# A change to a kernel

A Trainium2 kernel in Tile for eight cores. Each change is traced through the code before it is run; then its result is given, and at the end why.

## The inputs

From the reference program:

~~~python
D_MODEL = 2048
BATCH = 1
SEQ = 256
DEPTH = 1
HEAD_DIM = 64
N_NSA_HEADS = D_MODEL // (2 * HEAD_DIM)
N_NSA_KV = N_NSA_HEADS // 4
NSA_HPG = N_NSA_HEADS // N_NSA_KV
N_SB_HEADS = D_MODEL // (4 * HEAD_DIM)
N_FOX_HEADS = D_MODEL // (4 * HEAD_DIM)
MIX_WIDTH = (N_NSA_HEADS + N_SB_HEADS + N_FOX_HEADS) * HEAD_DIM
CMP_LEN = 32
CMP_STRIDE = 16
SLC_LEN = 64
SLC_TOPK = 8
WINDOW = 512
Q_BLOCK = 128
N_GROUPS = 4
EXPERTS_PER_GROUP = 4
N_EXPERTS = N_GROUPS * EXPERTS_PER_GROUP
INNER_TOPK = 2
D_FF_EXPERT = D_MODEL // 8
ALPHA = (2 * DEPTH) ** 0.25
BETA_INIT = (8 * DEPTH) ** -0.25
EPS = 1e-5
NEG_BIG = -1e30
SEL_BONUS = 1e6
NSA_Q_W = N_NSA_HEADS * HEAD_DIM
NSA_KV_W = N_NSA_KV * HEAD_DIM
SB_W = N_SB_HEADS * HEAD_DIM
FOX_W = N_FOX_HEADS * HEAD_DIM
PROJ_SIZES = (NSA_Q_W, NSA_KV_W, NSA_KV_W, NSA_KV_W, NSA_KV_W, NSA_KV_W, NSA_KV_W, 3 * N_NSA_HEADS, SB_W, SB_W, SB_W, FOX_W, FOX_W, FOX_W, N_FOX_HEADS)
V_PARTS = (2, 4, 6, 10, 13)
F32 = jnp.float32
~~~

The reference program's inputs, by name, type and shape, before any split over the cores:

~~~text
x: bfloat16 [1, 256, 2048]
w_in: bfloat16 [1, 2048, 5688]
cmp_pos_k: bfloat16 [1, 32, 64]
cmp_w1_k: bfloat16 [1, 32, 64, 64]
cmp_w2_k: bfloat16 [1, 64, 64]
cmp_pos_v: bfloat16 [1, 32, 64]
cmp_w1_v: bfloat16 [1, 32, 64, 64]
cmp_w2_v: bfloat16 [1, 64, 64]
fox_forget_bias: bfloat16 [1, 8]
norm_nsa: bfloat16 [1, 1024]
norm_sb: bfloat16 [1, 512]
norm_fox: bfloat16 [1, 512]
w_out: bfloat16 [1, 2048, 2048]
ln1_g: bfloat16 [1, 2048]
ln1_b: bfloat16 [1, 2048]
router_group_w: bfloat16 [1, 2048, 4]
router_group_b: bfloat16 [1, 4]
router_expert_w: bfloat16 [1, 2048, 16]
router_expert_b: bfloat16 [1, 16]
expert_w_gate: bfloat16 [1, 16, 2048, 256]
expert_w_up: bfloat16 [1, 16, 2048, 256]
expert_w_down: bfloat16 [1, 16, 256, 2048]
ln2_g: bfloat16 [1, 2048]
ln2_b: bfloat16 [1, 2048]
~~~

## The kernel

This version passes the check below.

~~~python
import contextlib
import numpy as np
import ml_dtypes
from concourse import mybir, bass
BF = mybir.dt.bfloat16
F32 = mybir.dt.float32
ACT = mybir.ActivationFunctionType
ALU = mybir.AluOpType
AX = mybir.AxisListType
GROUP = [list(range(8))]
ALPHA = 2.0 ** 0.25
EPS = 1e-5
NEG = -1e30
CORES = ("core_a", "core_b", "hbm")
C_NQ, C_CK, C_CV, C_SK, C_SV, C_WK, C_WV, C_NG = 0, 1024, 1280, 1536, 1792, 2048, 2304, 2560
C_SBQ, C_SBK, C_SBV, C_FQ, C_FK, C_FV, C_FF = 2608, 3120, 3632, 4144, 4656, 5168, 5680
def input_shard_spec():
    return {
        "w_out": (None, None, CORES),
        "fox_forget_bias": (None, CORES),
        "norm_sb": (None, CORES),
        "norm_fox": (None, CORES),
        "expert_w_gate": (None, CORES, None, None),
        "expert_w_up": (None, CORES, None, None),
        "expert_w_down": (None, None, None, CORES),
    }
def _consts():
    p = np.arange(128)
    ident = np.eye(128)
    causal = np.where(p[None, :] > p[:, None], NEG, 0.0)
    strict_t = np.where(p[:, None] >= p[None, :], NEG, 0.0)
    u = (p[:, None] <= p[None, :]).astype(np.float64)
    nl = -(p[:, None] >= p[None, :]).astype(np.float64)
    t = np.arange(256).reshape(2, 128).T
    n = np.arange(16)
    cmask = np.where(16 * n[None, None, :] + 31 > t[:, :, None], NEG, 0.0)
    valid = 0.5 * (t >= 31)
    ak = np.zeros((128, 256))
    ak[:3] = np.arange(256)[None, :]
    ae = np.zeros((128, 16))
    ae[:3] = (16 * n + 31)[None, :]
    ae[:3, 15] = 0
    iota1 = np.tile(np.arange(1, 129)[None, :], (128, 1))
    cb = np.concatenate([ident, causal, strict_t, u, nl, cmask.reshape(128, 32), iota1, valid], axis=1)
    aug = np.concatenate([ak[:3], ae[:3]], axis=1)
    sl = np.zeros((8, 3, 1024), dtype=np.float64)
    own = np.zeros((8, 34))
    for c in range(8):
        for h in range(4):
            s = float(np.float32(2.0 ** (-8.0 * (4 * (c // 2) + h + 1) / 16)))
            for i in range(3):
                hi = float(np.asarray(s).astype(ml_dtypes.bfloat16))
                sl[c, i, h * 256:(h + 1) * 256] = hi
                s -= hi
        for e in range(2):
            own[c, e * 16 + 2 * c + e] = 1.0
        own[c, 32] = 1 - c % 2
        own[c, 33] = c % 2
    return cb.astype(ml_dtypes.bfloat16), aug.astype(ml_dtypes.bfloat16), sl.astype(ml_dtypes.bfloat16), own.astype(np.float32)
def kernel(tc, ins, outs):
    nc = tc.nc
    cb_np, aug_np, sl_np, own_np = _consts()
    aug_d = nc.inline_tensor(aug_np, name="aug")
    cb_d = nc.inline_tensor(cb_np, name="cb")
    sl_d = nc.inline_tensor(sl_np, name="slopes")
    own_d = nc.inline_tensor(own_np, name="ownm")
    V, S, T, G = nc.vector, nc.scalar, nc.tensor, nc.gpsimd
    D = nc.sync
    w_in = ins["w_in"][0].rearrange("(k p) c -> p k c", p=128)
    x_d = ins["x"][0]
    S.preload_act_table_set("natural_log_exp_and_others")
    pid = nc.sync.partition_id()
    grp = pid // 2
    par = pid % 2
    with contextlib.ExitStack() as st:
        pool = st.enter_context(tc.sbuf_pool(name="sb", bufs=1))
        pp = st.enter_context(tc.psum_pool(name="ps", bufs=2))
        st.enter_context(tc.manual_schedule(engines={mybir.EngineType.PE, mybir.EngineType.DVE, mybir.EngineType.Activation, mybir.EngineType.Pool, mybir.EngineType.SP}))
        def sb(shape, dt, name, tag=None):
            return pool.tile(shape, dt, name=name, tag=tag or name)
        def ps(shape, dt, tag):
            return pp.tile(shape, dt, name=tag, tag=tag)
        xs = sb([128, 2, 2048], BF, "xs", "big0")
        cb = sb([128, cb_np.shape[1]], BF, "cb")
        x_v = x_d.rearrange("(t p) c -> p t c", p=128)
        D.dma_start(out=xs[:, :, 0:1024], in_=x_v[:, :, 0:1024])
        D.dma_start(out=cb[:, 0:128], in_=cb_d[:, 0:128])
        ident = cb[:, 0:128]
        causal = cb[:, 128:256]
        strict_t = cb[:, 256:384]
        cmask = cb[:, 640:672]
        iota1 = cb[:, 672:800]
        ub = cb[:, 384:512]
        cf = sb([128, 256], F32, "cf")
        u1 = sb([128, 256], BF, "u1")
        none_t = sb([128, 128], BF, "none")
        onesb = sb([128, 128], BF, "onesb")
        zb = sb([128, 512], BF, "zb")
        V.memset(zb[:], 0.0)
        def warm(n, N=256):
            wt = ps([128, 512], F32, "pp")
            for _ in range(n):
                T.matmul(wt[:, 0:N], zb[:, 0:128], zb[:, 0:N], start=True, stop=True)
        warm(18)
        validf = sb([128, 2], F32, "validf")
        epst = sb([128, 1], F32, "epst")
        hTv = sb([64, 4, 32], BF, "hTv")
        G.memset(hTv[:], 0.0)
        vc = sb([128, 4, 64], BF, "vc")
        G.memset(vc[:], 0.0)
        pc = sb([128, 2, 4, 32], BF, "pc")
        G.memset(pc[:], 0.0)
        G.memset(cf[:, 128:256], 1.0)
        G.memset(u1[:, 128:256], 1.0)
        G.memset(none_t[:], -1.0)
        G.memset(onesb[:], 1.0 / 1024)
        G.memset(epst[:], EPS)
        sgn = sb([2, 1], F32, "sgn")
        G.memset(sgn[:], 1.0)
        G.memset(sgn[0:1, :], -1.0)
        identf, f_one = cf[:, 0:128], cf[:, 128:256]
        b_nl = cb[:, 512:640]
        b_none = none_t[:]
        b_u1 = u1[:]
        def wdma(t_ap, cols, off):
            D.dma_start(out=t_ap, in_=w_in[:, :, bass.ds(off, cols)])
        kT = sb([67, 256], BF, "kT")
        kcT = sb([67, 16], BF, "kcT")
        posr = sb([32, 2, 64], BF, "posr")
        cw2 = sb([64, 2, 64], BF, "cw2")
        ngr = sb([8, 128], BF, "ngr")
        fb = sb([128, 1], BF, "fb")
        ngc = sb([128, 1], BF, "ngc")
        gbr = sb([32, 128], BF, "gbr")
        gpk = sb([128, 2, 16], BF, "gpk")
        rgw = sb([128, 16, 4], BF, "rgw")
        rew = sb([128, 16, 16], BF, "rew")
        ow = sb([128, 2, 20], BF, "ow")
        rb = sb([128, 20], BF, "rb")
        lno = sb([128, 3, 256], BF, "lno")
        gb2 = sb([2, 2048], BF, "gb2")
        G.dma_start(out=kT[64:67, :], in_=aug_d[:, 0:256])
        G.dma_start(out=kcT[64:67, :], in_=aug_d[:, 256:272])
        for i, s in enumerate("kv"):
            G.dma_start(out=posr[:, i, :], in_=ins["cmp_pos_" + s][0])
        G.dma_start(out=gbr[0:16, :], in_=ins["ln1_g"][0].rearrange("(k p) -> k p", p=128))
        G.dma_start(out=gbr[16:32, :], in_=ins["ln1_b"][0].rearrange("(k p) -> k p", p=128))
        G.dma_start(out=ngr[:], in_=ins["norm_nsa"][0].rearrange("(k p) -> k p", p=128))
        w_q = sb([128, 16, 256], BF, "w_q", "wq")
        for half in range(2):
            if half:
                D.dma_start(out=xs[:, :, 1024:2048], in_=x_v[:, :, 1024:2048])
            D.dma_start(out=w_q[:, 8 * half:8 * half + 8], in_=w_in[:, 8 * half:8 * half + 8, bass.ds(C_NQ + grp * 256, 256)])
        D.dma_start(out=cb[:, 128:], in_=cb_d[:, 128:])
        G.tensor_copy(cf[:, 0:128], ident)
        G.tensor_copy(u1[:, 0:128], cb[:, 384:512])
        G.tensor_copy(validf[:], cb[:, 800:802])
        for i, s in enumerate("kv"):
            G.dma_start(out=cw2[:, i, :], in_=ins["cmp_w2_" + s][0])
        G.dma_start(out=rgw[:], in_=ins["router_group_w"][0].rearrange("(p k) c -> p k c", p=128))
        G.dma_start(out=rew[:], in_=ins["router_expert_w"][0].rearrange("(p k) c -> p k c", p=128))
        G.dma_start(out=gpk[:, 0, :], in_=ins["ln1_g"][0].rearrange("(p k) -> p k", p=128))
        G.dma_start(out=gpk[:, 1, :], in_=ins["ln1_b"][0].rearrange("(p k) -> p k", p=128))
        G.dma_start(out=fb[:], in_=ins["fox_forget_bias"][0].partition_broadcast(128))
        G.dma_start(out=ngc[0:64, :], in_=ins["norm_sb"][0].rearrange("(p o) -> p o", o=1))
        G.dma_start(out=ngc[64:128, :], in_=ins["norm_fox"][0].rearrange("(p o) -> p o", o=1))
        w_k = sb([128, 16, 64], BF, "w_k")
        wdma(w_k[:], 64, C_SK + par * 512 + grp * 64)
        qT = sb([67, 4, 256], BF, "qT")
        qF = sb([64, 256], BF, "qF")
        kF = sb([64, 256], BF, "kF")
        def wload2(off0, off1, name, tag):
            t = sb([128, 16, 128], BF, name, tag)
            wdma(t[:, :, 0:64], 64, off0)
            wdma(t[:, :, 64:128], 64, off1)
            return t
        w_c = wload2(C_CK + grp * 64, C_CV + grp * 64, "w_c", "wt0")
        D.dma_start(out=qT[64:67].rearrange("p h t -> p (h t)"), in_=sl_d[bass.ds(pid, 1), :, :].rearrange("a r c -> (a r) c"))
        cw1 = sb([128, 2, 16, 64], BF, "cw1")
        for i, s in enumerate("kv"):
            for half in range(2):
                D.dma_start(out=cw1[half * 64:half * 64 + 64, i, :, :],
                            in_=ins["cmp_w1_" + s][0, half * 16:half * 16 + 16].rearrange("l d e -> d l e"))
        lgo = sb([2, 128], BF, "lgo")
        D.dma_start(out=lgo[:], in_=ins["ln1_g"][0, bass.ds(pid * 256, 256)].rearrange("(j p) -> j p", j=2))
        w_v1 = sb([128, 16, 80], BF, "w_v1")
        wdma(w_v1[:, :, 0:64], 64, C_SV + par * 512 + grp * 64)
        wdma(w_v1[:, :, 64:76], 12, C_NG + grp * 12)
        wdma(w_v1[:, :, 76:77], 1, C_FF + pid)
        own = sb([128, 34], F32, "own")
        D.dma_start(out=own[:], in_=own_d[bass.ds(pid, 1), :].rearrange("a c -> (a c)").partition_broadcast(128))
        w_sb = wload2(C_SBQ + pid * 64, C_SBK + pid * 64, "w_sb", "wt1")
        w_f = wload2(C_FQ + pid * 64, C_FK + pid * 64, "w_f", "wt2")
        D.dma_start(out=ow[:, :, 0:4], in_=ins["router_group_w"][0, bass.ds(pid * 256, 256)].rearrange("(j p) c -> p j c", j=2))
        D.dma_start(out=ow[:, :, 4:20], in_=ins["router_expert_w"][0, bass.ds(pid * 256, 256)].rearrange("(j p) c -> p j c", j=2))
        for i, nm_ in enumerate(("ln1_g", "ln1_b", "ln2_g")):
            D.dma_start(out=lno[:, i, :], in_=ins[nm_][0, bass.ds(pid * 256, 256)].partition_broadcast(128))
        w_v2 = sb([128, 16, 128], BF, "w_v2", "wt3")
        wdma(w_v2[:, :, 0:64], 64, C_SBV + pid * 64)
        wdma(w_v2[:, :, 64:128], 64, C_FV + pid * 64)
        w_o = sb([128, 8, 256], BF, "w_o")
        w_o2 = sb([128, 8, 256], BF, "w_o2")
        wo_d = ins["w_out"][0]
        D.dma_start(out=w_o[:], in_=wo_d[0:1024].rearrange("(r p) c -> p r c", p=128))
        xo = sb([128, 2, 256], BF, "xo")
        D.dma_start(out=xo[:], in_=x_v[:, :, bass.ds(pid * 256, 256)])
        def gate_dma(t_ap, src_ap):
            G.tensor_copy(t_ap, src_ap)
        xT = sb([128, 16, 256], BF, "xT", "big1")
        def xtrans(kq):
            pt = ps([128, 4, 256], BF, "pt")
            for j in range(4):
                k = kq * 4 + j
                for tt in range(2):
                    T.transpose(pt[:, j, tt * 128:(tt + 1) * 128], xs[:, tt, k * 128:(k + 1) * 128], ident)
            V.tensor_copy(xT[:, kq * 4:kq * 4 + 2, :], pt[:, 0:2])
            S.copy(xT[:, kq * 4 + 2:kq * 4 + 4, :], pt[:, 2:4])
        xtrans(0)
        xtrans(1)
        warm(8)
        def projT(w, M=128, c0=0):
            acc = ps([128, 256], F32, "pp")
            for k in range(16):
                T.matmul(acc[0:M, :], w[:, k, c0:c0 + M], xT[:, k, :], start=(k == 0), stop=(k == 15))
            return acc
        def projN(w, c0, N, acc, tts=(0, 1)):
            for tt in tts:
                for k in range(16):
                    T.matmul(acc[:, tt, 0:N], xT[:, k, tt * 128:(tt + 1) * 128], w[:, k, c0:c0 + N], start=(k == 0), stop=(k == 15))
        def projK(w, acc, ks):
            for k in ks:
                T.matmul(acc[:], w[:, k, :], xT[:, k, :], start=(k == 0), stop=(k == 15))
        aq = [ps([128, 256], F32, "pp") for _ in range(2)]
        for half in range(2):
            if half:
                xtrans(2)
                xtrans(3)
            for i in range(2):
                for k in range(8 * half, 8 * half + 8):
                    T.matmul(aq[i][:], w_q[:, k, i * 128:i * 128 + 128], xT[:, k, :], start=(k == 0), stop=(k == 15))
        for i in range(2):
            V.tensor_scalar(qT[0:64, 2 * i], aq[i][0:64], 0.125, None, op0=ALU.mult)
            S.mul(qT[0:64, 2 * i + 1], aq[i][64:128], 0.125)
        a = projT(w_k, 64)
        S.copy(kT[0:64], a[0:64])
        nm = sb([128, 2, 4], F32, "nm")
        rs = sb([128, 2, 4], F32, "rs")
        def score_mm(pr):
            sA = ps([128, 2, 256], F32, "sc")
            sB = ps([128, 2, 128], F32, "sc")
            for h in range(2):
                hh = 2 * pr + h
                T.matmul(sA[:, h, :], qT[:, hh, 128:256], kT[:, :], start=True, stop=False)
                T.matmul(sA[:, h, 128:256], ident, causal, start=False, stop=True)
            for h in range(2):
                hh = 2 * pr + h
                T.matmul(sB[:, h, :], qT[:, hh, 0:128], kT[:, 0:128], start=True, stop=False)
                T.matmul(sB[:, h, :], ident, causal, start=False, stop=True)
            return sA, sB
        def score_max(pr, sA, sB):
            V.reduce_max(nm[:, 1, 2 * pr:2 * pr + 2], sA[:], axis=AX.X, negate=True)
            V.reduce_max(nm[:, 0, 2 * pr:2 * pr + 2], sB[:], axis=AX.X, negate=True)
            return sb([128, 6, 128], BF, f"P{pr}")
        def exp_a(pr, P, sA):
            for h in range(2):
                hh = 2 * pr + h
                S.activation(P[:, 2 + 2 * h:4 + 2 * h, :].rearrange("p a b -> p (a b)"), sA[:, h, :], ACT.Exp, bias=nm[:, 1, hh:hh + 1], accum_out=rs[:, 1, hh:hh + 1])
        def exp_b(pr, P, sB):
            for h in range(2):
                hh = 2 * pr + h
                S.activation(P[:, h, :], sB[:, h, :], ACT.Exp, bias=nm[:, 0, hh:hh + 1], accum_out=rs[:, 0, hh:hh + 1])
        def ptrans(pr, P):
            ptp = ps([128, 6, 128], BF, "pt")
            for i in range(6):
                T.transpose(ptp[:, i, :], P[:, i, :], ident)
            return ptp, sb([128, 6, 128], BF, f"PT{pr}")
        posT = sb([128, 32], F32, "posT")
        pst = ps([128, 32], BF, "pt")
        T.transpose(pst[:], posr[:].rearrange("l i d -> l (i d)"), ident[0:32, 0:32])
        ac = ps([128, 256], F32, "pp")
        projK(w_c, ac, range(0, 6))
        sA0, sB0 = score_mm(0)
        P0 = score_max(0, sA0, sB0)
        exp_a(0, P0, sA0)
        exp_b(0, P0, sB0)
        V.tensor_copy(posT[:], pst[:])
        x2 = sb([128, 2, 16, 16], BF, "x2")
        projK(w_c, ac, range(6, 16))
        av = ac[:].rearrange("p (n l) -> p n l", l=16)
        for i in range(2):
            src = slice(64 * i, 64 * i + 64)
            for half in range(2):
                V.tensor_tensor(x2[64 * half:64 * half + 64, i, 0:15, :], av[src, half:half + 15, :],
                                posT[src, 16 * half:16 * half + 16].unsqueeze(1).to_broadcast([64, 15, 16]), op=ALU.add)
        sA1, sB1 = score_mm(1)
        ptp0, PT0 = ptrans(0, P0)
        S.copy(PT0[:], ptp0[:])
        P1 = score_max(1, sA1, sB1)
        pn = ps([128, 42], BF, "pt")
        T.transpose(pn[:, 10:42], gbr[:], ident[0:32, 0:32])
        gbb = sb([128, 2, 16], BF, "gbb")
        T.transpose(pn[:, 0:8], ngr[:], ident[0:8, 0:8])
        T.transpose(pn[:, 8:10], lgo[:], ident[0:2, 0:2])
        ngn = sb([128, 8], F32, "ngn")
        gof = sb([128, 2], F32, "gof")
        hk = ps([128, 256], F32, "po")
        hps = hk[0:64, 0:32].rearrange("p (i n) -> p i n", i=2)
        for i in range(2):
            for l in range(16):
                T.matmul(hps[:, i, 0:15], cw1[:, i, l, :], x2[:, i, 0:15, l], start=(l == 0), stop=(l == 15))
        hx = sb([64, 2, 15], F32, "hx")
        hg = sb([64, 2, 15], F32, "hg")
        hT = sb([64, 15], BF, "hT")
        V.tensor_copy(ngn[:], pn[:, 0:8])
        V.tensor_copy(gof[:], pn[:, 8:10])
        V.tensor_copy(gbb[:].rearrange("p i k -> p (i k)"), pn[:, 10:42])
        V.tensor_copy(hx[:], hps[:, :, 0:15])
        V.tensor_tensor(hg[:], hx[:], hx[:], op=ALU.mult)
        V.tensor_scalar(hg[:], hg[:], 0.044715, 1.0, op0=ALU.mult, op1=ALU.add)
        V.tensor_tensor(hg[:], hg[:], hx[:], op=ALU.mult)
        exp_a(1, P1, sA1)
        S.activation(hg[:], hg[:], ACT.Exp, scale=-2.0 * 0.7978845608028654)
        exp_b(1, P1, sB1)
        V.tensor_scalar(hg[:], hg[:], 1.0, None, op0=ALU.add)
        V.reciprocal(hg[:], hg[:])
        V.tensor_tensor(hT[:], hg[:, 0], hx[:, 0], op=ALU.mult)
        V.tensor_tensor(hTv[:, :, 0:15], hg[:, 1].unsqueeze(1).to_broadcast([64, 4, 15]), hx[:, 1].unsqueeze(1).to_broadcast([64, 4, 15]), op=ALU.mult)
        gpf = sb([128, 2, 16], F32, "gpf")
        rwf = sb([128, 20, 16], F32, "rwf")
        grw = sb([128, 2, 20, 16], F32, "grw")
        grs = sb([128, 2, 20], F32, "grs")
        owf = sb([128, 2, 20], F32, "owf")
        lnf = sb([128, 3, 256], F32, "lnf")
        G.tensor_copy(gpf[:], gpk[:])
        G.tensor_copy(rwf[:, 0:4], rgw[:].rearrange("p k c -> p c k"))
        G.tensor_copy(rwf[:, 4:20], rew[:].rearrange("p k c -> p c k"))
        for i in range(2):
            G.tensor_tensor(grw[:, i], rwf[:], gpf[:, i, :].unsqueeze(1).to_broadcast([128, 20, 16]), op=ALU.mult)
        G.dma_start(out=rb[:, 0:4], in_=ins["router_group_b"][0].partition_broadcast(128))
        G.dma_start(out=rb[:, 4:20], in_=ins["router_expert_b"][0].partition_broadcast(128))
        G.dma_start(out=gb2[0:1, :], in_=ins["ln2_g"][0].unsqueeze(0))
        G.dma_start(out=gb2[1:2, :], in_=ins["ln2_b"][0].unsqueeze(0))
        G.tensor_tensor(owf[:], ow[:], gof[:].unsqueeze(2).to_broadcast([128, 2, 20]), op=ALU.mult)
        G.tensor_copy(lnf[:], lno[:])
        a = ps([128, 2, 256], F32, "pp")
        projN(w_v1, 0, 77, a, (0, 1))
        v1 = sb([128, 2, 64], BF, "v1")
        gt = sb([128, 2, 12], F32, "gt")
        fz = sb([128, 2], F32, "fz")
        fa = sb([128, 2], F32, "fa")
        nlf = sb([128, 2], F32, "nlf")
        S.activation(gt[:], a[:, :, 64:76], ACT.Exp, scale=-1.0)
        V.tensor_tensor(fz[:], a[:, :, 76], fb[:].to_broadcast([128, 2]), op=ALU.add)
        V.tensor_copy(v1[:], a[:, :, 0:64])
        S.activation(fa[:], fz[:], ACT.Abs)
        S.activation(fa[:], fa[:], ACT.Exp, scale=-1.0)
        S.activation(fa[:], fa[:], ACT.Ln, bias=1.0)
        V.tensor_scalar(gt[:], gt[:], 1.0, None, op0=ALU.add)
        V.tensor_scalar(fz[:], fz[:], -1.0, 0.0, op0=ALU.mult, op1=ALU.max)
        ptp1, PT1 = ptrans(1, P1)
        PTs = [PT0, PT1]
        warm(2)
        kvp = hk[:, 64:192].rearrange("p (i n) -> p i n", i=2)
        T.matmul(kvp[0:64, 0, 0:15], cw2[:, 0, :], hT[:], start=True, stop=True)
        T.matmul(kvp[:, 1, :], hTv[:].rearrange("p h n -> p (h n)"), cw2[:, 1, :], start=True, stop=True)
        V.tensor_copy(PT1[:, 0:3], ptp1[:, 0:3])
        S.copy(PT1[:, 3:6], ptp1[:, 3:6])
        V.tensor_copy(kcT[0:64, 0:15], kvp[0:64, 0, 0:15])
        V.reciprocal(gt[:], gt[:])
        V.tensor_tensor(nlf[:], fz[:], fa[:], op=ALU.add)
        gtv = gt[:].rearrange("p t (h j) -> p t h j", j=3)
        gsel = sb([128, 2, 4], F32, "gsel")
        gsl2 = sb([128, 2, 4], F32, "gsl2")
        V.tensor_scalar(gsel[:], gtv[:, :, :, 1], own[:, 32:33], None, op0=ALU.mult)
        V.tensor_scalar(gsl2[:], gtv[:, :, :, 2], own[:, 33:34], None, op0=ALU.mult)
        V.reciprocal(rs[:], rs[:])
        nlh = sb([128, 2, 2], BF, "nlh")
        V.tensor_copy(nlh[:, 0], nlf[:])
        V.tensor_tensor(gsel[:], gsel[:], gsl2[:], op=ALU.add)
        V.tensor_tensor(nlh[:, 1], nlf[:], nlh[:, 0], op=ALU.subtract)
        V.tensor_tensor(rs[:], rs[:], gsel[:], op=ALU.mult)
        for h in range(4):
            hp = slice(32 * h, 32 * h + 32)
            S.copy(vc[hp, h, :], kvp[hp, 1, :])
        sC = ps([128, 2, 4, 16], F32, "sc")
        for tt in range(2):
            for h in range(4):
                o = sC[:, tt, h, 0:15]
                T.matmul(o, qT[:, h, tt * 128:(tt + 1) * 128], kcT[:, 0:15], start=True, stop=False)
                T.matmul(o, ident, cmask[:, tt * 16:tt * 16 + 15], start=False, stop=True)
        cm = sb([128, 2, 4], F32, "cm")
        cs = sb([128, 2, 4], F32, "cs")
        ce = sb([128, 2, 4, 15], F32, "ce")
        V.reduce_max(cm[:], sC[:, :, :, 0:15], axis=AX.X)
        V.tensor_tensor(ce[:], sC[:, :, :, 0:15], cm[:].unsqueeze(3).to_broadcast([128, 2, 4, 15]), op=ALU.subtract)
        S.activation(ce[:], ce[:], ACT.Exp)
        pv = ps([128, 2, 2, 2, 64], F32, "po")
        for pr in range(2):
            PT = PTs[pr]
            for h in range(2):
                T.matmul(pv[:, pr, 0, h, :], PT[:, h, :], v1[:, 0, :], start=True, stop=True)
            for h in range(2):
                T.matmul(pv[:, pr, 1, h, :], PT[:, 2 + 2 * h, :], v1[:, 0, :], start=True, stop=False)
                T.matmul(pv[:, pr, 1, h, :], PT[:, 3 + 2 * h, :], v1[:, 1, :], start=False, stop=True)
        on = sb([128, 2, 4, 64], F32, "on")
        for pr in range(2):
            hs = slice(2 * pr, 2 * pr + 2)
            V.tensor_tensor(on[:, :, hs], pv[:, pr], rs[:, :, hs].unsqueeze(3).to_broadcast([128, 2, 2, 64]), op=ALU.mult)
        V.tensor_copy(pc[:, :, :, 0:15], ce[:])
        V.reduce_sum(cs[:], ce[:], axis=AX.X)
        V.reciprocal(cs[:], cs[:])
        V.tensor_tensor(cs[:], cs[:], gtv[:, :, :, 0], op=ALU.mult)
        V.tensor_tensor(cs[:], cs[:], validf[:].unsqueeze(2).to_broadcast([128, 2, 4]), op=ALU.mult)
        sF = ps([128, 384], F32, "po")
        for i_ in range(2):
            nb = [nlh[:, i_, t_:t_ + 1].to_broadcast([128, 128]) for t_ in range(2)]
            T.matmul(sF[:, 128:384], nb[0], b_u1, start=(i_ == 0), stop=False)
            T.matmul(sF[:, 256:384], nb[1], b_u1[:, 0:128], start=False, stop=False)
            T.matmul(sF[:, 0:128], nb[0], b_u1[:, 0:128], start=False, stop=False)
        T.matmul(sF[:, 0:128], ident, causal, start=False, stop=False)
        T.matmul(sF[:, 256:384], ident, causal, start=False, stop=False)
        aS = ps([128, 256], F32, "pp")
        projK(w_sb, aS, range(0, 4))
        pcT = sb([128, 2, 128], BF, "pcT")
        ptc = ps([128, 2, 128], BF, "pt")
        for tt in range(2):
            T.transpose(ptc[:, tt, :], pc[:, tt].rearrange("p h n -> p (h n)"), ident)
        S.copy(pcT[:], ptc[:])
        projK(w_sb, aS, range(4, 10))
        poc = ps([128, 2, 4, 64], F32, "po")
        for tt in range(2):
            T.matmul(poc[:, tt].rearrange("p h d -> p (h d)"), pcT[:, tt, :], vc[:].rearrange("p h d -> p (h d)"), start=True, stop=True)
        projK(w_sb, aS, range(10, 16))
        obn = sb([128, 2, 256], BF, "obn")
        oc = sb([128, 2, 4, 64], F32, "oc")
        V.tensor_tensor(oc[:], poc[:], cs[:].unsqueeze(3).to_broadcast([128, 2, 4, 64]), op=ALU.mult)
        V.tensor_tensor(obn[:].rearrange("p t (h d) -> p t h d", h=4), oc[:], on[:], op=ALU.add)
        qS = sb([64, 256], BF, "qS")
        kS = sb([64, 256], BF, "kS")
        S.mul(qS[:], aS[0:64], 0.125)
        S.copy(kS[:], aS[64:128])
        aF = ps([128, 256], F32, "pp")
        projK(w_f, aF, range(0, 6))
        zA = ps([128, 384], F32, "sc")
        T.matmul(zA[:, 0:256], kS[:, 0:128], qS[:, :], start=True, stop=False)
        T.matmul(zA[:, 0:128], ident, strict_t, start=False, stop=True)
        T.matmul(zA[:, 256:384], kS[:, 128:256], qS[:, 128:256], start=True, stop=False)
        T.matmul(zA[:, 256:384], ident, strict_t, start=False, stop=True)
        sp = sb([128, 384], F32, "sp")
        sa = sb([128, 384], F32, "sa")
        S.activation(sa[:], zA[:], ACT.Abs)
        S.activation(sa[:], sa[:], ACT.Exp, scale=-1.0)
        S.activation(sa[:], sa[:], ACT.Ln, bias=1.0)
        mine1a = sb([128, 2, 256], BF, "mine1a")
        ev1a = sb([128, 8, 2, 256], BF, "ev1a", "big2")
        mine1b = sb([128, 132], F32, "mine1b")
        mine1bb = mine1b[:, 0:128].bitcast(BF)
        st1 = mine1b[:, 128:132]
        ev1b = sb([128, 8, 132], F32, "ev1b")
        AG = "R p f -> S p R f"
        wgu = [sb([128, 16, 512], BF, f"wgu{e}") for e in range(2)]
        def egate(e, i, q, gate):
            gate_dma(wgu[e][0:1, 8 * q, 256 * i:256 * i + 1], gate)
        def eload(e, i, q):
            src = ins[("expert_w_gate", "expert_w_up")[i]][0, e].rearrange("(k p) c -> p k c", p=128)
            D.dma_start(out=wgu[e][:, 8 * q:8 * q + 8, 256 * i:256 * i + 256], in_=src[:, 8 * q:8 * q + 8])
        with tc.collective(replica_groups=GROUP, shared_outs=[ev1a[:], ev1b[:]], sems=2) as cc:
            pot = ps([128, 2, 256], BF, "pt")
            for ch in range(2):
                for tt in range(2):
                    T.transpose(pot[:, ch, tt * 128:(tt + 1) * 128], obn[:, tt, ch * 128:(ch + 1) * 128], ident)
            V.tensor_copy(mine1a[:], pot[:])
            V.reduce_sum(grs[:], grw[:], axis=AX.X)
            inc = cc.remote_dma_broadcast_einops(ev1a[:].rearrange("p r t c -> p r (t c)"), mine1a[:].rearrange("p t c -> p (t c)"), remote_sem=cc.sems[0], repeat=AG)
            cc.wait_inc(cc.sems[0], inc, acquire=[ev1a[:]])
            gate_dma(w_o2[0:1, 0, 0:1], mine1a[0:1, 0, 0:1])
            gate_dma(w_o2[64:65, 0, 0:1], mine1a[64:65, 0, 0:1])
            egate(0, 0, 0, mine1a[0:1, 0, 0:1])
            projK(w_f, aF, range(6, 16))
            V.tensor_scalar(qF[:], aF[0:64, :], 0.125, None, op0=ALU.mult)
            V.scalar_tensor_tensor(sp[:], zA[:], 0.0, sa[:], op0=ALU.max, op1=ALU.add)
            sph = sb([128, 2, 384], BF, "sph")
            V.tensor_copy(sph[:, 0], sp[:])
            S.copy(kF[:], aF[64:128, :])
            for k in (6, 7):
                S.mul(w_o[:, k], w_o[:, k], ngn[:, k:k + 1])
            V.tensor_tensor(sph[:, 1], sp[:], sph[:, 0], op=ALU.subtract)
            zB = ps([128, 384], F32, "sc")
            T.matmul(zB[:, 0:256], kS[:, 0:128], qS[:, :], start=True, stop=False)
            T.matmul(zB[:, 256:384], kS[:, 128:256], qS[:, 128:256], start=False, stop=False)
            for c_ in (0, 256):
                T.matmul(zB[:, c_:c_ + 128], ident, strict_t, start=False, stop=False)
            av2 = ps([128, 2, 256], F32, "pp")
            v2 = sb([128, 2, 128], BF, "v2")
            projN(w_v2, 0, 128, av2, (0,))
            V.tensor_copy(v2[:, 0], av2[:, 0, 0:128])
            T.matmul(sF[:, 0:128], qF[:, 0:128], kF[:, 0:128], start=False, stop=False)
            T.matmul(sF[:, 128:384], qF[:, 128:256], kF[:, :], start=False, stop=True)
            for i_ in range(2):
                T.matmul(zB[:, 0:256], b_nl, sph[:, i_, 0:256], start=False, stop=False)
                T.matmul(zB[:, 256:384], b_nl, sph[:, i_, 256:384], start=False, stop=False)
                T.matmul(zB[:, 128:256], b_none, sph[:, i_, 256:384], start=False, stop=(i_ == 1))
            fm = sb([128, 2], F32, "fm")
            fs = sb([128, 2], F32, "fs")
            PF = sb([128, 3, 128], BF, "PF")
            aT = sb([128, 384], BF, "aT")
            V.reduce_max(fm[:, 1:2], sF[:, 128:384], axis=AX.X, negate=True)
            V.reduce_max(fm[:, 0:1], sF[:, 0:128], axis=AX.X, negate=True)
            ngf = sb([128, 1], F32, "ngf")
            V.tensor_copy(ngf[:], ngc[:])
            S.activation(PF[:, 1:3, :].rearrange("p a b -> p (a b)"), sF[:, 128:384], ACT.Exp, bias=fm[:, 1:2], accum_out=fs[:, 1:2])
            S.activation(PF[:, 0, :], sF[:, 0:128], ACT.Exp, bias=fm[:, 0:1], accum_out=fs[:, 0:1])
            S.activation(aT[:], zB[:], ACT.Exp)
            xa = sb([128, 2, 256], F32, "xa")
            nsum = sb([128, 4, 512], BF, "nsum")
            nsq = sb([128, 4, 512], BF, "nsq")
            e1 = ev1a[:].rearrange("p (g b) t c -> p g b (t c)", b=2)
            for g_ in (2, 3):
                G.tensor_tensor(nsum[:, g_], e1[:, g_, 0], e1[:, g_, 1], op=ALU.add)
            V.tensor_tensor(nsum[:, 0:2], e1[:, 0:2, 0], e1[:, 0:2, 1], op=ALU.add)
            for k in range(0, 3):
                V.tensor_scalar(w_o[:, k], w_o[:, k], ngn[:, k:k + 1], None, op0=ALU.mult)
            S.activation(nsq[:, 0:2], nsum[:, 0:2], ACT.Square)
            def v2b(ks):
                for k in ks:
                    T.matmul(av2[:, 1, 0:128], xT[:, k, 128:256], w_v2[:, k, :], start=(k == 0), stop=(k == 15))
            v2b(range(0, 10))
            ptf = ps([128, 3, 128], BF, "pt")
            for i in range(3):
                T.transpose(ptf[:, i, :], PF[:, i, :], ident)
            v2b(range(10, 16))
            PFT = sb([128, 3, 128], BF, "PFT")
            V.tensor_copy(PFT[:], ptf[:])
            V.reciprocal(fs[:], fs[:])
            V.tensor_copy(v2[:, 1], av2[:, 1, 0:128])
            pof = ps([128, 2, 64], F32, "po")
            pos_ = ps([128, 2, 64], F32, "po")
            T.matmul(pos_[:, 0, :], aT[:, 0:128], v2[:, 0, 0:64], start=True, stop=True)
            T.matmul(pos_[:, 1, :], aT[:, 128:256], v2[:, 0, 0:64], start=True, stop=False)
            T.matmul(pos_[:, 1, :], aT[:, 256:384], v2[:, 1, 0:64], start=False, stop=True)
            T.matmul(pof[:, 0, :], PFT[:, 0, :], v2[:, 0, 64:128], start=True, stop=True)
            T.matmul(pof[:, 1, :], PFT[:, 1, :], v2[:, 0, 64:128], start=True, stop=False)
            T.matmul(pof[:, 1, :], PFT[:, 2, :], v2[:, 1, 64:128], start=False, stop=True)
            warm(2)
            ob = sb([128, 2, 128], BF, "ob")
            V.tensor_tensor(nsq[:, 2], nsum[:, 2], nsum[:, 2], op=ALU.mult)
            junk = sb([128, 64], F32, "junk")
            V.tensor_copy(ob[:, :, 0:64], pos_[:])
            V.tensor_tensor(ob[:, :, 64:128], pof[:], fs[:].unsqueeze(2).to_broadcast([128, 2, 64]), op=ALU.mult)
            for sg_ in range(2):
                for tt in range(2):
                    S.activation(junk[:], ob[:, tt, 64 * sg_:64 * sg_ + 64], ACT.Square, scale=512.0 ** -0.5, accum_out=st1[:, tt * 2 + sg_:tt * 2 + sg_ + 1])
            warm(2)
            V.tensor_tensor(nsq[:, 3], nsum[:, 3], nsum[:, 3], op=ALU.mult)
            pob = ps([128, 256], BF, "pt")
            for tt in range(2):
                T.transpose(pob[:, tt * 128:(tt + 1) * 128], ob[:, tt, :], ident)
            V.tensor_scalar(mine1bb, pob[:], ngf[:], None, op0=ALU.mult)
            for k in range(3, 6):
                V.tensor_scalar(w_o[:, k], w_o[:, k], ngn[:, k:k + 1], None, op0=ALU.mult)
            inc = cc.remote_dma_broadcast_einops(ev1b[:], mine1b[:], remote_sem=cc.sems[1], repeat=AG)
            cc.wait_inc(cc.sems[1], inc, acquire=[ev1b[:]])
            egate(0, 0, 1, mine1bb[0:1, 0:1])
            egate(0, 1, 0, mine1bb[0:1, 0:1])
            egate(0, 1, 1, mine1bb[0:1, 0:1])
        D.dma_start(out=w_o2[0:64], in_=wo_d[1024:1536].rearrange("(r p) c -> p r c", p=64))
        D.dma_start(out=w_o2[64:128], in_=wo_d[1536:2048].rearrange("(r p) c -> p r c", p=64))
        ev1 = ev1b[:].bitcast(BF)
        eload(0, 0, 0)
        for e, i, q in ((0, 0, 1), (0, 1, 0), (0, 1, 1)):
            eload(e, i, q)
        nsv = nsum[:].rearrange("p g (t c) -> p (g t) c", c=256)
        nqv = nsq[:].rearrange("p g (t c) -> p (g t) c", c=256)
        xoT = ps([128, 2, 256], BF, "pt")
        for j in range(2):
            for tt in range(2):
                T.transpose(xoT[:, j, tt * 128:(tt + 1) * 128], xo[:, tt, j * 128:(j + 1) * 128], ident)
        S.mul(xa[:], xoT[:], ALPHA)
        m0 = [ps([128, 256], F32, "pt") for _ in range(2)]
        def m0mm(j):
            for k in range(8):
                T.matmul(m0[j][:], w_o[:, k, j * 128:(j + 1) * 128], nsv[:, k, :], start=(k == 0), stop=(k == 7))
        ssn = ps([128, 256], F32, "po")
        for k in range(8):
            T.matmul(ssn[:], onesb[:], nqv[:, k, :], start=(k == 0), stop=(k == 7))
        rinn = sb([128, 256], F32, "rinn")
        S.activation(rinn[:], ssn[:], ACT.Ln, bias=epst[:])
        S.activation(rinn[:], rinn[:], ACT.Exp, scale=-0.5)
        m0mm(0)
        mine2 = [sb([128, 256], BF, f"mine2{t_}") for t_ in range(2)]
        ev2 = [sb([128, 8, 264], BF, f"ev2{t_}", ("cw1", "ev21")[t_]) for t_ in range(2)]
        for j in range(2):
            G.tensor_copy(ev2[j][:, :, 256:258], gbb[:].rearrange("p i (r j) -> p j r i", j=2)[:, j])
        mine3 = sb([128, 2, 26], F32, "mine3")
        ev3 = sb([128, 8, 52], F32, "ev3")
        def bcast(dst, col):
            T.matmul(dst, col.to_broadcast([128, 128]), identf, start=True, stop=True)
        with tc.collective(replica_groups=GROUP, shared_outs=[ev2[0][:], ev2[1][:], ev3[:]], sems=3) as cc:
            m0mm(1)
            rT = sb([128, 2, 256], F32, "rT")
            rTg = sb([128, 2, 256], F32, "rTg")
            V.tensor_tensor(rT[:, 0], m0[0][:], rinn[:], op=ALU.mult)
            V.tensor_tensor(rT[:, 0], rT[:, 0], xa[:, 0], op=ALU.add)
            gb = ps([128, 40], F32, "po")
            T.matmul(gb[:], f_one, grs[:].rearrange("p i c -> p (i c)"), start=True, stop=True)
            warm(4)
            rinv = sb([128, 4], F32, "rinv")
            V.reduce_sum(rinv[:], ev1b[:, :, 128:132].rearrange("p r s -> p s r"), axis=AX.X)
            S.activation(rinv[:], rinv[:], ACT.Ln, bias=epst[:])
            S.activation(rinv[:], rinv[:], ACT.Exp, scale=-0.5)
            V.tensor_tensor(rT[:, 1], m0[1][:], rinn[:], op=ALU.mult)
            V.tensor_tensor(rT[:, 1], rT[:, 1], xa[:, 1], op=ALU.add)
            S.mul(rTg[:, 0], rT[:, 0], gof[:, 0:1])
            S.mul(rTg[:, 1], rT[:, 1], gof[:, 1:2])
            GB = sb([128, 2, 20], F32, "GB")
            V.tensor_copy(GB[:, 0, :], gb[:, 0:20])
            V.tensor_tensor(GB[:, 1, :], gb[:, 20:40], rb[:], op=ALU.add)
            rbc = ps([128, 256], F32, "po")
            for tt in range(2):
                for sg_ in range(2):
                    T.matmul(rbc[64 * sg_:64 * sg_ + 64, tt * 128:(tt + 1) * 128], rinv[:, tt * 2 + sg_:tt * 2 + sg_ + 1].to_broadcast([128, 64]), identf, start=True, stop=True)
            warm(5)
            rB = sb([128, 256], BF, "rB")
            ev1s = sb([128, 8, 256], BF, "ev1s", "big0")
            V.tensor_copy(rB[:], rbc[:])
            for q in range(4):
                ks = slice(2 * q, 2 * q + 2)
                V.tensor_tensor(ev1s[:, ks, :], ev1[:, ks, 0:256], rB[:].unsqueeze(1).to_broadcast([128, 2, 256]), op=ALU.mult)
            for j in range(2):
                mj = ps([128, 256], F32, ("sc", "pp")[j])
                for k in range(8):
                    T.matmul(mj[:], w_o2[:, k, j * 128:(j + 1) * 128], ev1s[:, k, :], start=(k == 0), stop=(k == 7))
                V.scalar_tensor_tensor(mine2[j][:], mj[:], gof[:, j:j + 1], rTg[:, j], op0=ALU.mult, op1=ALU.add)
                V.tensor_tensor(rT[:, j], rT[:, j], mj[:], op=ALU.add)
                inc = cc.remote_dma_broadcast_einops(ev2[j][:, :, 0:256], mine2[j][:], remote_sem=cc.sems[j], repeat=AG)
                cc.wait_inc(cc.sems[j], inc, acquire=[ev2[j][:]])
            ptr = ps([128, 2, 256], F32, "pt")
            pl = ps([128, 2, 20], F32, "po")
            for j in range(2):
                for tt in range(2):
                    T.transpose(ptr[:, tt, j * 128:(j + 1) * 128], rT[:, j, tt * 128:(tt + 1) * 128], identf)
            for tt in range(2):
                for j in range(2):
                    T.matmul(pl[:, tt, :], rT[:, j, tt * 128:(tt + 1) * 128], owf[:, j, :], start=(j == 0), stop=(j == 1))
            r = sb([128, 2, 256], F32, "r")
            for tt in range(2):
                V.bn_stats(mine3[:, tt, 0:6], ptr[:, tt])
            V.tensor_copy(mine3[:, :, 6:26], pl[:])
            S.copy(r[:], ptr[:])
            inc = cc.remote_dma_broadcast_einops(ev3[:], mine3[:].rearrange("p t c -> p (t c)"), remote_sem=cc.sems[2], repeat=AG)
            cc.wait_inc(cc.sems[2], inc, acquire=[ev3[:]])
        wd_d = ins["expert_w_down"][0].rearrange("e (f p) c -> p e f c", p=128)
        wd = [sb([128, 4, 2, 256], BF, f"wd{q}", f"wt{q}") for q in range(4)]
        for i, q in ((0, 0), (0, 1), (1, 0), (1, 1)):
            egate(1, i, q, mine3[0:1, 0, 0:1])
            eload(1, i, q)
        for q in range(4):
            gate_dma(wd[q][0:1, 0, 0, 0:1], mine3[0:1, 0, 0:1])
            D.dma_start(out=wd[q][:], in_=wd_d[:, 4 * q:4 * q + 4])
        acc = [[[ps([128, 258], F32, "pp"), ps([128, 258], F32, "sc")] for f in range(2)]]
        def gu(e, f, i, js):
            for j in js:
                for r_ in range(8):
                    c0 = i * 256 + f * 128
                    T.matmul(acc[e][f][i][:], wgu[e][:, 2 * r_ + j, c0:c0 + 128], ev2[j][:, r_, 0:258], start=(j == 0 and r_ == 0), stop=(j == 1 and r_ == 7))
        for f in range(2):
            for i in range(2):
                gu(0, f, i, (0,))
        def ln_stats(ev, name, n):
            mv = sb([128, n, 2], F32, name + "mv")
            g = sb([128, n, 8, 6], F32, name + "g")
            V.tensor_copy(g[:], ev.rearrange("p r t c -> p t r c"))
            for tt in range(n):
                V.bn_aggr(mv[:, tt, :], g[:, tt].rearrange("p r c -> p (r c)"))
            rstd = sb([128, n], F32, name + "rstd")
            nmr = sb([128, n], F32, name + "nmr")
            lnv = sb([128, n], F32, name + "lnv")
            S.activation(lnv[:], mv[:, :, 1], ACT.Ln, bias=epst[:])
            S.activation(rstd[:], lnv[:], ACT.Exp, scale=-0.5)
            V.scalar_tensor_tensor(nmr[:], mv[:, :, 0], -1.0, rstd[:], op0=ALU.mult, op1=ALU.mult)
            return mv, lnv, rstd, nmr
        ev3v = ev3[:].rearrange("p r (t c) -> p r t c", t=2)
        mv, lnv, rstd, nmr = ln_stats(ev3v[:, :, :, 0:6], "l1", 2)
        rowh = [sb([128, 2, 2, 2], BF, f"rowh{p_}") for p_ in range(2)]
        rows = [sb([128, 2, 2], F32, f"rows{p_}") for p_ in range(2)]
        B4 = [sb([128, 2, 256], F32, f"B4{p_}") for p_ in range(2)]
        cg = sb([128, 2, 2, 2, 2], F32, "cg")
        def row_hi(p_):
            V.tensor_copy(rowh[p_][:, 0], rows[p_][:])
        def row_lo(p_):
            V.tensor_tensor(rowh[p_][:, 1], rows[p_][:], rowh[p_][:, 0], op=ALU.subtract)
        def brow(p_, tag):
            pB = ps([128, 2, 256], F32, tag)
            for i in range(2):
                for tt in range(2):
                    for h_ in range(2):
                        T.matmul(pB[:, i, tt * 128:(tt + 1) * 128], rowh[p_][:, h_, tt, i:i + 1].to_broadcast([128, 128]), ident, start=(h_ == 0 and tt == 0 and i == 0), stop=(h_ == 1 and tt == 1 and i == 1))
            S.copy(B4[p_][:], pB[:])
        tl = {}
        def t_a(e, f, i):
            t = tl[e, f, i] = sb([128, 256], F32, f"t{e}{f}{i}", f"t{f}{i}")
            V.tensor_copy(cg[:, e, f, i], acc[e][f][i][:, 256:258])
            V.tensor_tensor(t[:], acc[e][f][i][:, 0:256], B4[0][:, 0], op=ALU.mult)
        def t_b(e, f, i):
            t = tl[e, f, i]
            V.scalar_tensor_tensor(t[:], B4[0][:, 1], cg[:, e, f, i, 0:1], t[:], op0=ALU.mult, op1=ALU.add)
            if i == 0:
                S.activation(t[:], t[:], ACT.Silu, bias=cg[:, e, f, 0, 1:2])
        V.tensor_copy(rows[0][:, :, 0], rstd[:])
        V.tensor_copy(rows[0][:, :, 1], nmr[:])
        row_hi(0)
        row_lo(0)
        brow(0, "pt")
        gu(0, 0, 0, (1,))
        lg = sb([128, 2, 20], F32, "lg")
        V.reduce_sum(lg[:], ev3v[:, :, :, 6:26].rearrange("p r t c -> p t c r"), axis=AX.X)
        for tt in range(2):
            V.scalar_tensor_tensor(lg[:, tt], lg[:, tt], rstd[:, tt:tt + 1], GB[:, 1, :], op0=ALU.mult, op1=ALU.add)
            V.scalar_tensor_tensor(lg[:, tt], GB[:, 0, :], nmr[:, tt:tt + 1], lg[:, tt], op0=ALU.mult, op1=ALU.add)
        gm = sb([128, 2], F32, "gm")
        oh = sb([128, 2, 4], F32, "oh")
        ge = sb([128, 2, 4], F32, "ge")
        gw = sb([128, 2], F32, "gw")
        V.reduce_max(gm[:], lg[:, :, 0:4], axis=AX.X)
        V.tensor_tensor(ge[:], lg[:, :, 0:4], gm[:].unsqueeze(2).to_broadcast([128, 2, 4]), op=ALU.subtract)
        V.tensor_scalar(oh[:], ge[:], 0.0, -1e30, op0=ALU.is_lt, op1=ALU.mult)
        S.activation(ge[:], ge[:], ACT.Exp)
        em = sb([128, 2, 4, 4], F32, "em")
        V.tensor_tensor(em[:], lg[:, :, 4:20].rearrange("p t (g e) -> p t g e", g=4), oh[:].unsqueeze(3).to_broadcast([128, 2, 4, 4]), op=ALU.add)
        m8 = sb([128, 2, 8], F32, "m8")
        emf = em[:].rearrange("p t g e -> p t (g e)")
        for tt in range(2):
            V.max(m8[:, tt, :], emf[:, tt])
        w2 = sb([128, 2, 2], F32, "w2")
        V.tensor_tensor(w2[:, :, 1], m8[:, :, 1], m8[:, :, 0], op=ALU.subtract)
        S.activation(w2[:, :, 1], w2[:, :, 1], ACT.Exp)
        S.preload_act_table_set("silu_and_others")
        gu(0, 0, 1, (1,))
        for i in range(2):
            gu(0, 1, i, (1,))
        ownv = own[:, 0:32].rearrange("p (a b) -> p a b", a=2)
        mk = sb([128, 2, 16], F32, "mk")
        V.tensor_tensor(mk[:], emf, m8[:, :, 1:2].to_broadcast([128, 2, 16]), op=ALU.is_ge)
        dw = sb([128, 2], F32, "dw")
        gx = sb([128, 2, 2, 16], F32, "gx")
        eq = sb([128, 2, 16], F32, "eq")
        t_a(0, 0, 0)
        V.reduce_sum(gw[:], ge[:], axis=AX.X)
        V.tensor_scalar(w2[:, :, 0], w2[:, :, 1], 1.0, None, op0=ALU.add)
        t_b(0, 0, 0)
        V.tensor_tensor(gw[:], gw[:], w2[:, :, 0], op=ALU.mult)
        t_a(0, 0, 1)
        V.reciprocal(w2[:, :, 0], gw[:])
        t_b(0, 0, 1)
        V.tensor_tensor(w2[:, :, 1], w2[:, :, 1], w2[:, :, 0], op=ALU.mult)
        t_a(0, 1, 0)
        V.tensor_tensor(dw[:], w2[:, :, 0], w2[:, :, 1], op=ALU.subtract)
        t_b(0, 1, 0)
        for tt in range(2):
            V.tensor_scalar(eq[:, tt], emf[:, tt], m8[:, tt, 0:1], dw[:, tt:tt + 1], op0=ALU.is_equal, op1=ALU.mult)
        for tt in range(2):
            V.scalar_tensor_tensor(eq[:, tt], mk[:, tt], w2[:, tt, 1:2], eq[:, tt], op0=ALU.mult, op1=ALU.add)
        for e in range(2):
            V.tensor_tensor(gx[:, :, e, :], eq[:], ownv[:, e].unsqueeze(1).to_broadcast([128, 2, 16]), op=ALU.mult)
        V.reduce_sum(rows[1][:], gx[:], axis=AX.X)
        row_hi(1)
        t_a(0, 1, 1)
        row_lo(1)
        t_b(0, 1, 1)
        ho = sb([128, 2, 256], F32, "ho")
        for tt in range(2):
            G.tensor_scalar(ho[:, tt], r[:, tt], rstd[:, tt:tt + 1], nmr[:, tt:tt + 1], op0=ALU.mult, op1=ALU.add)
            G.tensor_tensor(ho[:, tt], ho[:, tt], lnf[:, 0], op=ALU.mult)
            G.tensor_tensor(ho[:, tt], ho[:, tt], lnf[:, 1], op=ALU.add)
        ev4t = [sb([128, 2, 8, 256], BF, f"ev4{e}", ("wq", "big2")[e]) for e in range(2)]
        ev4 = [[ev4t[e][:, f] for f in range(2)] for e in range(2)]
        PART = ((0, 0, 256), (1, 0, 128), (1, 128, 128))
        def down(e, f, i):
            tt, c0, n = PART[i]
            for rr in range(8):
                T.matmul(py[i][:], ev4[e][f][:, rr, tt * 128:(tt + 1) * 128], wd[rr // 2][:, (rr % 2) * 2 + e, f, c0:c0 + n],
                         start=(e == 0 and f == 0 and rr == 0), stop=(e == 1 and f == 1 and rr == 7))
        with tc.collective(replica_groups=GROUP, shared_outs=[ev4t[0][:], ev4t[1][:]], sems=4) as cc:
            def gate(e, f):
                G.tensor_tensor(tl[e, f, 0][:], tl[e, f, 0][:], B4[1][:, e], op=ALU.mult)
            def send4(e, f):
                hid = sb([128, 256], BF, f"hid{e}{f}", f"hid{f}")
                V.scalar_tensor_tensor(hid[:], tl[e, f, 1][:], cg[:, e, f, 1, 1:2], tl[e, f, 0][:], op0=ALU.add, op1=ALU.mult)
                s_ = cc.sems[2 * e + f]
                inc = cc.remote_dma_broadcast_einops(ev4[e][f], hid[:], remote_sem=s_, repeat=AG)
                cc.wait_inc(s_, inc, acquire=[ev4[e][f]])
            acc.append([[ps([128, 258], F32, "pt"), ps([128, 258], F32, "po")]])
            gu(1, 0, 0, (0, 1))
            brow(1, "po")
            gate(0, 0)
            gate(0, 1)
            gu(1, 0, 1, (0, 1))
            send4(0, 0)
            send4(0, 1)
            t_a(1, 0, 0)
            t_b(1, 0, 0)
            gate(1, 0)
            acc[1].append([ps([128, 258], F32, "pp"), ps([128, 258], F32, "sc")])
            gu(1, 1, 0, (0, 1))
            t_a(1, 0, 1)
            t_b(1, 0, 1)
            t_a(1, 1, 0)
            t_b(1, 1, 0)
            send4(1, 0)
            gate(1, 1)
            gu(1, 1, 1, (0, 1))
            t_a(1, 1, 1)
            t_b(1, 1, 1)
            send4(1, 1)
            S.preload_act_table_set("natural_log_exp_and_others")
            py = [ps([128, 256], F32, "pt"), ps([128, 128], F32, "po"), ps([128, 128], F32, "pt")]
            for e, f, i in ((0, 0, 0), (0, 0, 1), (0, 0, 2), (0, 1, 0), (1, 0, 0), (1, 1, 0)):
                down(e, f, i)
        r2 = sb([128, 2, 256], F32, "r2")
        mine5 = [sb([128, n // 2 + 6], F32, f"mine5{i}") for i, (_, _, n) in enumerate(PART)]
        ev5 = [sb([128, 8, n // 2 + 6], F32, f"ev5{i}") for i, (_, _, n) in enumerate(PART)]
        y = [sb([128, 2048], BF, f"y{t_}", ("y0", "nsum")[t_]) for t_ in range(2)]
        od = outs[0][0].rearrange("(t p) c -> p t c", p=128)
        with tc.collective(replica_groups=GROUP, shared_outs=[e_[:] for e_ in ev5], sems=3) as cc:
            def send5(i):
                tt, c0, n = PART[i]
                c = slice(c0, c0 + n)
                V.scalar_tensor_tensor(r2[:, tt, c], ho[:, tt, c], ALPHA, py[i][:], op0=ALU.mult, op1=ALU.add)
                V.bn_stats(mine5[i][:, n // 2:], r2[:, tt, c])
                V.tensor_tensor(mine5[i][:, 0:n // 2].bitcast(BF), r2[:, tt, c], lnf[:, 2, c], op=ALU.mult)
                inc = cc.remote_dma_broadcast_einops(ev5[i][:], mine5[i][:], remote_sem=cc.sems[i], repeat=AG)
                cc.wait_inc(cc.sems[i], inc, acquire=[ev5[i][:]])
            send5(0)
            for i in (1, 2):
                for e, f in ((0, 1), (1, 0), (1, 1)):
                    down(e, f, i)
                send5(i)
        mrow2 = [sb([2, 128], BF, f"mrow2{t_}") for t_ in range(2)]
        pfs = {}
        mv2 = [sb([128, 2], F32, f"mv2{t_}") for t_ in range(2)]
        lnv2 = sb([128, 2], F32, "lnv2")
        g2 = [sb([128, 8, 6], F32, "g20"), sb([128, 16, 6], F32, "g21")]
        rstd2 = [sb([128, 1], F32, f"rstd2{t_}") for t_ in range(2)]
        def stats_g(i):
            n = PART[i][2] // 2
            dst = g2[0][:] if i == 0 else g2[1][:, 8 * i - 8:8 * i]
            V.tensor_copy(dst, ev5[i][:, :, n:])
        def stats_a(tt):
            V.bn_aggr(mv2[tt][:], g2[tt][:].rearrange("p r c -> p (r c)"))
            S.activation(lnv2[:, tt:tt + 1], mv2[tt][:, 1:2], ACT.Ln, bias=epst[:])
            S.activation(mv2[tt][:, 1:2], lnv2[:, tt:tt + 1], ACT.Exp, scale=0.5)
            S.activation(rstd2[tt][:], lnv2[:, tt:tt + 1], ACT.Exp, scale=-0.5)
        def stats_t(tt):
            T.transpose(pm2[:, tt], mv2[tt][:], identf)
        def stats_m(tt):
            V.tensor_scalar(mrow2[tt][:], pm2[:, tt], sgn[:], None, op0=ALU.mult)
        def ident_part(i, qs):
            tt, c0, n = PART[i]
            u = ev5[i][:].bitcast(BF)[:, :, 0:n]
            for q in qs:
                if c0 == 0 and (tt, q) not in pfs:
                    pfs[tt, q] = ps([128, 512], F32, (("pp", "sc", "pt", "pp"), ("sc", "pt", "po", "pp"))[tt][q])
                T.matmul(pfs[tt, q][:].rearrange("p (r c) -> p r c", r=2)[:, :, c0:c0 + n], ident, u[:, 2 * q:2 * q + 2, :], start=(c0 == 0), stop=False)
        def row_part(tt):
            for q in range(4):
                T.matmul(pfs[tt, q][:], mrow2[tt][:], gb2[:, q * 512:q * 512 + 512], start=False, stop=True)
        def evac(tt, q):
            c = slice(q * 512, q * 512 + 512)
            o0 = c.start if tt == 1 and q >= 2 else c.start - 512
            if q % 2:
                V.tensor_scalar(y[tt][:, c], pfs[tt, q][:], rstd2[tt][:], None, op0=ALU.mult)
            else:
                S.mul(y[tt][:, c], pfs[tt, q][:], rstd2[tt][:])
            if q % 2 or (tt, q) == (1, 2):
                D.dma_start(out=od[:, tt, o0:c.stop], in_=y[tt][:, o0:c.stop])
        pmt = ps([128, 512], F32, "po")
        pm2 = pmt[0:2, 0:256].rearrange("p (t c) -> p t c", t=2)
        pfs[1, 0] = ps([128, 512], F32, "sc")
        def fill(n):
            for _ in range(n):
                T.matmul(pfs[1, 0][:, 0:256], zb[:, 0:128], zb[:, 0:256], start=True, stop=True)
        fill(4)
        ident_part(0, range(4))
        stats_g(0)
        stats_a(0)
        stats_t(0)
        stats_m(0)
        fill(4)
        stats_g(1)
        ident_part(1, range(3))
        row_part(0)
        stats_g(2)
        stats_a(1)
        stats_t(1)
        stats_m(1)
        evac(0, 0)
        evac(0, 1)
        evac(0, 2)
        evac(0, 3)
        ident_part(2, range(3))
        ident_part(1, (3,))
        ident_part(2, (3,))
        row_part(1)
        for q in range(4):
            evac(1, q)
~~~

## The check

Each version is built for the chip and then run in the instruction-level simulator with its race detector on. The run must end, and the outputs must be finite and agree with the reference within bounds. A version can fail by a data race, a semaphore race, a deadlock, NaN or inf, wrong values, a read of memory that it has not written, or a refusal by the build. The simulator fills memory that was never written with NaN and refuses most reads of bytes that still belong to an earlier tile. Tile gives a tile its slot at its first write; tiles of one tag take their slots in the order in which the code first writes them, while other ready work may be reordered; a deadlock over slots is found when the kernel is built. The race detector takes semaphore waits and drains, with what follows from them, as order. Queue order serves between TensorE's matmuls and transposes, except in the row-tile case below; on another engine it does not order a compute instruction's write after an earlier compute instruction's read, whatever the distance. It also counts as data races, when nothing orders them, two engines on one PSUM bank and 32-partition quadrant, reads included; two matmuls from different row tiles of one tiling mode into one bank and quadrant; and two Pool instructions in which different Q7 cores both read or both write the same 16 partitions, the cores being counted from each operand's start partition. A wait on an engine's compute instruction covers its earlier compute instructions. Most reads of SBUF or PSUM bytes last written under another tensor's name are refused, padding included.

## Change 1, to the kernel above

~~~diff
--- before.py
+++ after.py
@@ -861,13 +861,13 @@
                 if c0 == 0 and (tt, q) not in pfs:
                     pfs[tt, q] = ps([128, 512], F32, (("pp", "sc", "pt", "pp"), ("sc", "pt", "po", "pp"))[tt][q])
                 T.matmul(pfs[tt, q][:].rearrange("p (r c) -> p r c", r=2)[:, :, c0:c0 + n], ident, u[:, 2 * q:2 * q + 2, :], start=(c0 == 0), stop=False)
-        def row_part(tt):
-            for q in range(4):
+        def row_part(tt, qs):
+            for q in qs:
                 T.matmul(pfs[tt, q][:], mrow2[tt][:], gb2[:, q * 512:q * 512 + 512], start=False, stop=True)
         def evac(tt, q):
             c = slice(q * 512, q * 512 + 512)
             o0 = c.start if tt == 1 and q >= 2 else c.start - 512
-            if q % 2:
+            if q % 2 and (tt, q) != (0, 3):
                 V.tensor_scalar(y[tt][:, c], pfs[tt, q][:], rstd2[tt][:], None, op0=ALU.mult)
             else:
                 S.mul(y[tt][:, c], pfs[tt, q][:], rstd2[tt][:])
@@ -887,19 +887,19 @@
         stats_m(0)
         fill(4)
         stats_g(1)
-        ident_part(1, range(3))
-        row_part(0)
+        row_part(0, (0, 1))
         stats_g(2)
         stats_a(1)
+        evac(0, 1)
         stats_t(1)
         stats_m(1)
+        row_part(0, (2, 3))
         evac(0, 0)
-        evac(0, 1)
         evac(0, 2)
         evac(0, 3)
-        ident_part(2, range(3))
-        ident_part(1, (3,))
-        ident_part(2, (3,))
-        row_part(1)
+        for q in range(4):
+            ident_part(1, (q,))
+            ident_part(2, (q,))
+        row_part(1, (1, 0, 3, 2))
         for q in range(4):
             evac(1, q)
~~~

### Trace

1. The diff, hunk by hunk.
 - `row_part` takes a list `qs`; it touches `pfs[tt, q]`, `mrow2[tt]` and `gb2`.
 - `evac` sends (0, 3) to ScalarE instead of VectorE; it touches `pfs[0, 3]`, `rstd2[0]` and `y[0]` columns 1536:2048.
 - In the tail, `ident_part(1, range(3))` leaves its place after `stats_g(1)`, and `row_part(0)` splits into (0, 1) and (2, 3).
 - `evac(0, 1)` moves ahead of `stats_t(1)` and of `evac(0, 0)`.
 - `ident_part(1)` and `ident_part(2)` now alternate per q after the evacuations of half 0.
 - `row_part(1, (1, 0, 3, 2))` changes the order of q. No semaphore, shape or tag name changes.

2. `row_part` with `qs`. For half 0 the calls give q = 0, 1 and then 2, 3; for half 1 they give 1, 0, 3, 2. Each q appears once per half. Each matmul is `mrow2[tt][:]` [2, 128] against `gb2[:, q * 512:q * 512 + 512]` with `start=False, stop=True`, into its own bank. `row_part(0, ...)` needs `mrow2[0]`, which `stats_m(0)` writes earlier. `row_part(1, ...)` follows `stats_m(1)`. This part holds.

3. `evac(0, 3)` on ScalarE. `S.mul(y[0][:, 1536:2048], pfs[0, 3][:], rstd2[0][:])` reads a 512-column fp32 bank and writes bf16 to SBUF. The form and operand kinds are those of `evac(0, 0)`: ScalarE may read PSUM, and its write goes to SBUF, so the 4-byte PSUM write rule is not involved. `rstd2[0]` is written by `stats_a(0)` before that. The operand is legal.

4. PSUM slots, two per tag. Does the new order of first writes form a cycle?
 - sc: `fill(4)` first writes `pfs[1, 0]`, then `ident_part(0)` first writes `pfs[0, 1]`. Both keep their places.
 - pp: `pfs[0, 0]` and `pfs[0, 3]` come first. `pfs[1, 3]` comes third, so it needs a release, the earliest being the one after `evac(0, 0)`. Of TensorE's work on its bank that evacuation needs only `ident_part(0)` and `row_part(0, (0, 1))`, which precede it on TensorE, and it is issued before the q loop.
 - pt: `py[0]` and `py[2]` are released by `send5(0)` and `send5(2)`. `pfs[0, 2]` takes one slot and `pfs[1, 1]` the other.
 - po: `pmt` is first written at `stats_t(0)`, beside `py[1]`. `pfs[1, 2]` then takes `py[1]`'s slot, which `send5(1)` freed.
 No instruction waits on a later one of its own engine, so no cycle appears.

5. Accumulation in half 1. For q = 0, `ident_part(1, (0,))` has `start=True` on columns 0:128 of each 256-column block of `pfs[1, 0]`; the Trainium skill's PSUM page says this clears the written-bits of the whole bank on the quadrants written. `ident_part(2, (0,))` then writes columns 128:256 of each block with `start=False` where the bits are clear, so it overwrites. `row_part(1, ...)` adds to both. Middle trip q = 2 and last trip q = 3 do the same in their own banks. The fills into `pfs[1, 0]` all precede its `start=True`. The values come out as intended.

6. `pmt`. `stats_t(1)` writes `pm2[:, 1]` after `stats_m(0)` has read `pm2[:, 0]` on VectorE, and Tile orders a pair of engines on one bank. `evac(0, 1)`, now before `stats_t(1)`, works on another bank and reads `rstd2[0]`, already written. No PSUM conflict arises.

7. `evac(0, 1)` and its DMA. The lines are `o0 = c.start if tt == 1 and q >= 2 else c.start - 512` and `if q % 2 or (tt, q) == (1, 2): D.dma_start(out=od[:, tt, o0:c.stop], in_=y[tt][:, o0:c.stop])`. For (0, 1), c = 512:1024 and o0 = 0, so the DMA reads `y[0][:, 0:1024]`. Who has written columns 0:512 by then? Those bytes belong to `evac(0, 0)`, which writes c = 0:512 by `S.mul`. In the new order `evac(0, 0)` is written after `row_part(0, (2, 3))`, later than this DMA.

8. Can a wait still bring `evac(0, 0)` ahead of the DMA? Tile derives dependencies in the order of the code: the DMA comes first, so the later `S.mul` into columns 0:512 is a write after a read and is held until the DMA has read. The order is fixed the wrong way round. At the DMA, `y[0]` holds only columns 512:1024, from `V.tensor_scalar`. `y[0]` has its own tag `"y0"`, used by no other tile in the printed kernel, so columns 0:512 were never written under that name, and the simulator holds NaN there.

9. Does a later DMA cover the same output columns? (0, 0) has even q and is not (1, 2), so it issues none. (0, 2) issues none. (0, 3) has c = 1536:2048 and o0 = 1024, which gives 1024:2048. So the first 512 output columns of token half 0 receive only the unwritten bytes.

10. The remaining transfers. (0, 3) follows `evac(0, 2)`, and both halves of 1024:2048 are written by ScalarE before it. For half 1, (1, 0) precedes (1, 1), which sends 0:1024; (1, 2) sends 1024:1536; (1, 3) sends 1536:2048. All these are covered.

11. Weighing. Slots, accumulation and operand types close. The DMA inside `evac(0, 1)` reads `y[0][:, 0:512]` before `evac(0, 0)` writes it. The code order fixes this, so it occurs on every schedule, and Tile's dependency makes it an ordered read rather than a race. NaN in the output is the consequence of that same read. The forecast is a failure as a read of never-written memory.

Verdict before the run: it reads memory that it has not written, or goes out of bounds (chance of passing: 3 in 100).

### Result

The version read memory that it had not written, or went out of bounds.

~~~text
concourse.bass_interp.WorkerFailure: Worker process crashed during simulation: 1 (exit code 1), 2 (exit code 1), 3 (exit code 1), 4 (exit code 1), 5 (exit code 1), 6 (exit code 1), 7 (exit code 1), 8 (exit code 1)
Worker 1 raised RuntimeError: Attempt to read data for sbuf tensor y0_1318 (id: 173) accessed memory that's partially uninitialized
(The other workers' errors are in this exception's `raised`, and on stderr.)
~~~

## Trying a fix

Steps 7 and 8 of the trace found this fault. The message's tensor y0_1318 is the tile `y[0]` of tag `"y0"`, partially uninitialized because columns 0:512 await `evac(0, 0)`. All eight workers run the same tail, hence 1 to 8; the text quoted is Worker 1's.

~~~diff
--- before.py
+++ after.py
@@ -891,9 +891,9 @@
         stats_g(2)
         stats_a(1)
+        evac(0, 0)
         evac(0, 1)
         stats_t(1)
         stats_m(1)
         row_part(0, (2, 3))
-        evac(0, 0)
         evac(0, 2)
         evac(0, 3)
~~~

With `evac(0, 0)` first, ScalarE writes columns 0:512 before VectorE writes 512:1024 and the DMA reads 0:1024. Its bank is complete after `row_part(0, (0, 1))`, and `rstd2[0]` exists. The early release helps `pfs[1, 3]`; no slot, tag or semaphore is added. A second fault in the per-q order of half 1 could still have been hidden, but the slots and the accumulation recount cleanly. A pass is likely. Chance of passing: 93 in 100.

The patched version passed the check.

The run confirms that calling `evac(0, 0)` first cures the fault; the patched version was not run on a chip. The forecast's "before VectorE writes 512:1024" holds only for the order of the code: the two writes are on different engines, into disjoint columns and from different banks, so neither waits for the other. It is enough that both precede the DMA. Only the early place of `evac(0, 1)` ahead of its neighbour is given up. Moving `evac(0, 1)` back behind the later `evac(0, 0)` would also mend it, losing its early place.

## Why change 1 failed

Most reads, a store's DMA among them, need all their bytes written first, and Tile takes dependencies in code order; the first rule comes from the check and the message, the order from the code. Before the change, `evac(0, 0)` stood directly ahead of `evac(0, 1)`, which protected the store. The output would be wrong on a chip too (not run): columns 0:512 of token half 0 would receive whatever bytes SBUF held at `y[0][:, 0:512]`.

The trace in hindsight. The forecast was right, and for the right cause. Steps 7 and 8 decided it, and step 9 rightly found that no later DMA covers those columns. The patched version moves only `evac(0, 0)`, earlier, and keeps the order of first writes from step 4 and the accumulation order from step 5, so its pass settles both for the check. Step 11's choice of an unwritten read over NaN is settled by the message, which refuses the read itself.

To carry over. When a call that also issues a store is moved, check the whole range the store reads, not just the part that call writes: for each part of that range, the write whose bytes the store should take must still come earlier in the code.
